# A change to a kernel

A Trainium2 kernel in Tile for eight cores. Each change is traced through the code before it is run; then its result is given, and at the end why.

## The inputs

From the reference program:

~~~python
D_MODEL = 1024
BATCH = 1
SEQ = 1024
DEPTH = 2
GRID_W = 64
RET_HEADS = 4
RET_DK = 128
RET_DV = 128
RET_CHUNK = 128
NA_HEADS = 8
NA_DH = 64
NA_KH = 8
NA_KW = 16
GQA_HEADS = 8
GQA_KV_HEADS = 2
GQA_DH = 64
Q_BLOCK = 128
ROPE_THETA = 10000.0
RMS_EPS = 1e-6
LN_EPS = 1e-5
RET_W = RET_HEADS * RET_DV
NA_W = NA_HEADS * NA_DH
GQA_W = GQA_HEADS * GQA_DH
GQA_KV_W = GQA_KV_HEADS * GQA_DH
IN_SEGMENTS = (
    ("ret_q", RET_HEADS * RET_DK, False),
    ("ret_k", RET_HEADS * RET_DK, False),
    ("ret_v", RET_W, True),
    ("ret_z", RET_W, False),
    ("na_q", NA_W, False),
    ("na_k", NA_W, False),
    ("na_v", NA_W, True),
    ("na_z", NA_W, False),
    ("gqa_q", GQA_W, False),
    ("gqa_k", GQA_KV_W, False),
    ("gqa_v", GQA_KV_W, True),
    ("gqa_z", GQA_W, False),
    ("gate_a", D_MODEL, False),
    ("gate_b", D_MODEL, False),
    ("gate_c", D_MODEL, False),
)
D_IN = sum(s for _, s, _ in IN_SEGMENTS)
~~~

The reference program's inputs, by name, type and shape, before any split over the cores:

~~~text
x: bfloat16 [1, 1024, 1024]
w_in: bfloat16 [2, 1024, 8448]
ret_theta_fwd: bfloat16 [2, 4]
ret_theta_bwd: bfloat16 [2, 4]
ret_gn_gain: bfloat16 [2, 512]
na_rpb: bfloat16 [2, 8, 15, 31]
gqa_q_norm: bfloat16 [2, 64]
gqa_k_norm: bfloat16 [2, 64]
w_branch_a: bfloat16 [2, 512, 1024]
w_branch_b: bfloat16 [2, 512, 1024]
w_branch_c: bfloat16 [2, 512, 1024]
w_out: bfloat16 [2, 1024, 1024]
ln_gain: bfloat16 [2, 1024]
ln_bias: bfloat16 [2, 1024]
~~~

## The kernel

This version passes the check below.

~~~python
import contextlib
import math
import numpy as np
import concourse.bass as bass
from concourse import mybir
from concourse.masks import make_identity
from concourse.kernels.custom_comms.mesh import tile_mesh_allgather_device, tile_mesh_alltoall_device
BF = mybir.dt.bfloat16
F16 = mybir.dt.float16
F32 = mybir.dt.float32
I32 = mybir.dt.int32
ALU = mybir.AluOpType
ACTF = mybir.ActivationFunctionType
X = mybir.AxisListType.X
ET = mybir.EngineType
G8 = [list(range(8))]
ALL = ("core_a", "core_b", "hbm")
DEPTH = 2
L = 1024
D = 1024
ALPHA = (2.0 * DEPTH) ** 0.25
NEG = -1.0e30
SCR = 128.0 ** -0.5
SEG = {}
_o = 0
for _n, _s in (("rq", 512), ("rk", 512), ("rv", 512), ("rz", 512), ("nq", 512), ("nk", 512), ("nv", 512),
               ("nz", 512), ("cq", 512), ("ck", 128), ("cv", 128), ("cz", 512), ("ga", 1024), ("gb", 1024), ("gc", 1024)):
    SEG[_n] = _o
    _o += _s
KB0 = [0, 0, 0, 1, 2, 3, 4, 4]
NKB = [4, 4, 5, 5, 5, 5, 4, 4]
QI = [[i for i in range(8) if KB0[i] <= kb < KB0[i] + NKB[i]] for kb in range(8)]
POFF = [sum(len(QI[j]) for j in range(kb)) for kb in range(9)]
def input_shard_spec():
    return {
        "x": (None, ALL, None),
        "na_rpb": (None, ALL, None, None),
        "ret_theta_fwd": (None, ("core_a", "core_b")),
        "ret_theta_bwd": (None, ("core_a", "core_b")),
        "ret_gn_gain": (None, ("core_a", "core_b")),
    }
def _tables():
    t = np.arange(L, dtype=np.float32)
    inv = 1.0 / (10000.0 ** np.linspace(0.0, 1.0, 64, dtype=np.float32))
    ang = t[:, None] * inv[None, :]
    c, s = np.cos(ang), np.sin(ang)
    lay = lambda a: np.ascontiguousarray(a.reshape(-1, 128, a.shape[-1]).transpose(1, 0, 2)).astype(np.float32)
    half = np.zeros((2, 128, 1040), np.float32)
    for h in range(2):
        half[h, :, 0:256] = lay(c[512 * h:512 * h + 512]).reshape(128, 256)
        half[h, :, 256:512] = lay(s[512 * h:512 * h + 512]).reshape(128, 256)
        tl = np.arange(512, dtype=np.float32)
        dq = 512 - tl if h == 0 else tl + 1
        dk = 511 - tl if h == 0 else tl
        half[h, :, 528:1040] = dq[None, :]
        half[h, :, 512:516] = dk.reshape(4, 128).T
        half[h, :, 516] = h
        half[h, :, 517] = 1 - h
    n = 16
    iax = 10000.0 ** (-np.arange(n, dtype=np.float32) / n)
    row, col = np.floor(t / 64), t % 64
    a = np.concatenate([row[:, None] * iax, col[:, None] * iax], -1)
    ac, as_ = np.cos(a), np.sin(a)
    g = lay(np.concatenate([ac, ac, -as_, as_], -1))
    gk = np.zeros((8, 128, 2, 128), np.float32)
    for p in range(8):
        b = 4 * (p % 2) + 2 * ((p // 2) % 2)
        gk[p] = g[:, b:b + 2]
    q = np.arange(64)
    cs = np.clip(q - 8, 0, 48)
    k = np.arange(64)
    ok = (k[None] >= cs[:, None]) & (k[None] < cs[:, None] + 16)
    cm = np.where(ok, 0.0, NEG).astype(np.float32)
    flip = np.zeros((128, 128), np.float32)
    for p in range(128):
        flip[p, 64 * (p // 64) + 63 - p % 64] = 1.0
    cm = np.concatenate([np.concatenate([cm[::-1], cm[::-1]], 0), flip], 1)
    return half, g, gk, cm
def kernel(tc, ins, outs):
    nc = tc.nc
    pid = nc.partition_id()
    half_np, g_np, gk_np, cm_np = _tables()
    half_d = nc.inline_tensor(half_np, "t_half")
    g_d = nc.inline_tensor(g_np, "t_g")
    gk_d = nc.inline_tensor(gk_np, "t_gk")
    cm_d = nc.inline_tensor(cm_np, "t_cm")
    scr = nc.dram_tensor("rpb_scr", [15, DEPTH, 160], BF)
    w_in = ins["w_in"]
    rh = pid // 2
    kvh = pid // 4
    half = pid % 2
    mate = (pid // 2) * 2 + 1 - pid % 2
    qoff = ((pid // 2) % 2) * 2
    with contextlib.ExitStack() as es:
        P1 = es.enter_context(tc.sbuf_pool(name="const", bufs=1))
        PW = es.enter_context(tc.sbuf_pool(name="wts", bufs=1))
        PA = es.enter_context(tc.sbuf_pool(name="act", bufs=1))
        P2 = es.enter_context(tc.sbuf_pool(name="work", bufs=2))
        PSB = es.enter_context(tc.psum_pool(name="psb", bufs=4))
        PSM = es.enter_context(tc.psum_pool(name="psm", bufs=2))
        PSA = es.enter_context(tc.psum_pool(name="psa", bufs=2))
        def big():
            return PSB.tile([128, 512], F32, tag="big", name="big")
        def mm():
            return PSM.tile([128, 512], F32, tag="mm", name="mm")
        def warm(n, lhsT, rhs):
            ps = mm()
            for _ in range(n):
                nc.tensor.matmul(ps[:], lhsT=lhsT, rhs=rhs, start=True, stop=True)
        def acc(shape, dt=F32):
            return PSA.tile(shape, dt, tag="acc", name="acc")
        def load_w1(l, gate=None):
            wr = w_in[l].rearrange("(k p) c -> p k c", p=128)
            wn = PW.tile([128, 8, 128], BF, tag="wn", name="wn")
            wret = PW.tile([128, 8, 512], BF, tag="wret", name="wret")
            wkv = PW.tile([128, 8, 128], BF, tag="wkv", name="wkv")
            ws = PW.tile([128, 8, 256], BF, tag="ws", name="ws")
            def ld(dst, off, n, idx):
                nc.sync.dma_start(out=dst, in_=wr[:, :, bass.ds(idx * n + off, n)])
            def first():
                ld(wn[:, :, 0:64], SEG["nq"], 64, pid)
                ld(wn[:, :, 64:128], SEG["nk"], 64, pid)
            def second():
                if gate is not None:
                    nc.scalar.copy(wkv[0:1, 0, :].rearrange("p (j c) -> p j c", j=2)[:, :, 0:1], gate[0:1, 1, 3, 124:126].unsqueeze(2))
                ld(wkv[:, :, 0:64], SEG["ck"], 64, kvh)
                ld(wkv[:, :, 64:128], SEG["cv"], 64, kvh)
                if gate is not None:
                    nc.scalar.copy(wret[0:1, 0, :].rearrange("p (j c) -> p j c", j=4)[:, :, 0:1], gate[0:1, 1, 3, 124:128].unsqueeze(2))
                for j, n in enumerate(("rq", "rk", "rv", "rz")):
                    ld(wret[:, :, 128 * j:128 * j + 128], SEG[n], 128, rh)
            def third():
                if gate is not None:
                    nc.scalar.copy(ws[0:1, 0, :].rearrange("p (j c) -> p j c", j=4)[:, :, 0:1], gate[0:1, 1, 3, 124:128].unsqueeze(2))
                for j, n in enumerate(("cq", "nv", "nz", "cz")):
                    ld(ws[:, :, 64 * j:64 * j + 64], SEG[n], 64, pid)
            return (wn, wret, wkv, ws), (first, second, third)
        def load_w2(l):
            wr = w_in[l].rearrange("(k p) c -> p k c", p=128)
            wg = PW.tile([128, 8, 3, 128], BF, tag="wg", name="wg")
            for j in range(3):
                nc.sync.dma_start(out=wg[:, :, j, :], in_=wr[:, :, bass.ds(pid * 128 + SEG["ga"] + 1024 * j, 128)])
            wxa = PW.tile([128, 4, 128], BF, tag="wxa", name="wxa")
            nc.sync.dma_start(out=wxa[:], in_=ins["w_branch_a"][l].rearrange("(h d) c -> d h c", d=128)[:, :, bass.ds(pid * 128, 128)])
            wx = [wxa]
            for n in ("w_branch_b", "w_branch_c"):
                t = PW.tile([128, 8, 128], BF, tag="wx" + n[-1], name="wx")
                for a in range(2):
                    nc.sync.dma_start(out=t[64 * a:64 * a + 64], in_=ins[n][l].rearrange("(h d) c -> d h c", d=64)[:, :, bass.ds(pid * 128, 128)])
                wx.append(t)
            return wg, wx
        def load_wo(l, gate):
            wo = PA.tile([128, 8, 1024], BF, tag="wo", name="wo")
            nc.scalar.copy(wo[0:1].rearrange("p (q k) c -> p q k c", q=2)[:, :, 0, 0:1], gate)
            for q in range(2):
                nc.sync.dma_start(out=wo[:, 4 * q:4 * q + 4, :], in_=ins["w_out"][l][q * 512:q * 512 + 512, :].rearrange("(k p) c -> p k c", p=128))
            return wo
        def rsqrt(v, n, tag):
            y = P2.tile([128, n], F32, tag=tag + "y", name="y")
            t = P2.tile([128, n], F32, tag=tag + "t", name="t")
            nc.vector.tensor_scalar(out=y[:].bitcast(I32), in0=v.bitcast(I32), scalar1=-0.5, scalar2=1597463007.0, op0=ALU.mult, op1=ALU.add)
            for _ in range(2):
                nc.vector.tensor_tensor(out=t[:], in0=y[:], in1=y[:], op=ALU.mult)
                nc.vector.scalar_tensor_tensor(out=t[:], in0=t[:], scalar=-0.5, in1=v, op0=ALU.mult, op1=ALU.mult)
                nc.vector.scalar_tensor_tensor(out=y[:], in0=t[:], scalar=1.5, in1=y[:], op0=ALU.add, op1=ALU.mult)
            return y
        def bc(ap, shape):
            return ap.to_broadcast(shape)
        def gather_x(src, gb):
            xo = PA.tile([128, 2, 4, 128], BF, tag="xo", name="xo")
            for h in range(2):
                pt = acc([128, 4, 128], BF)
                for k in range(4):
                    nc.tensor.transpose(pt[:, k, :], src[:, (4 * h + k) * 128:(4 * h + k + 1) * 128], ident[:])
                if gb is None:
                    if h == 0:
                        nc.vector.tensor_copy(xo[:, h], pt[:])
                    else:
                        nc.scalar.copy(xo[:, h], pt[:])
                else:
                    for k in range(4):
                        g, b = gb[0][:, 4 * h + k:4 * h + k + 1], gb[1][:, 4 * h + k:4 * h + k + 1]
                        if h == 0:
                            nc.vector.tensor_scalar(out=xo[:, h, k, :], in0=pt[:, k, :], scalar1=g, scalar2=b, op0=ALU.mult, op1=ALU.add)
                        else:
                            nc.scalar.activation(xo[:, h, k, :], pt[:, k, :], ACTF.Identity, bias=b, scale=g)
            xa = PA.tile([128, 2, 8, 4, 128], BF, tag="xa", name="xa")
            xav = [xa[:, h].rearrange("p r k c -> p r (k c)") for h in range(2)]
            with tc.collective(replica_groups=G8, shared_outs=xav, sems=2) as cc:
                incs = []
                for h in range(2):
                    incs.append(cc.remote_dma_broadcast_einops(xav[h], xo[:, h].rearrange("p k c -> p (k c)"), remote_sem=cc.sems[h], repeat="R p f -> S p R f"))
                for h in range(2):
                    cc.wait_inc(cc.sems[h], incs[h], acquire=[xav[h]])
            return xa, xo
        def load_gq():
            gq = PA.tile([128, 8, 128], F32, name="gq", tag="gq")
            nc.sync.dma_start(out=gq[:], in_=g_d[:])
            return gq
        def load_ln(l):
            t = P1.tile([128, 2, D], BF, name="lgb", tag="lgb")
            nc.sync.dma_start(out=t[:, 0, :], in_=ins["ln_gain"][l].partition_broadcast(128))
            nc.sync.dma_start(out=t[:, 1, :], in_=ins["ln_bias"][l].partition_broadcast(128))
            return t
        def na_tables(l):
            tm = tts[l]
            nc.gpsimd.tensor_tensor(out=tm[:], in0=tts[l][:], in1=bc(cmt[:, 0:64].unsqueeze(1), [128, 16, 64]), op=ALU.add)
            bi = P2.tile([128, 10, 64], BF, name="bi", tag="bi")
            nc.vector.tensor_copy(bi[:], tm[:, 3:13, :])
            nc.vector.memset(bi[64:128, 0, :], NEG)
            nc.vector.memset(bi[0:64, 8, :], NEG)
            nc.vector.memset(bi[:, 9, :], NEG)
            return tm, bi
        def gqa_tables(l):
            g32 = P1.tile([128, 2, 2, 64], F32, name="g32", tag="g32")
            nc.vector.tensor_scalar(out=g32[:, 0, 0, :], in0=qkg[:, l, 0, :], scalar1=0.125, scalar2=None, op0=ALU.mult)
            nc.vector.tensor_copy(g32[:, 1, 0, :], qkg[:, l, 1, :])
            nc.vector.tensor_copy(g32[:, :, 1, 0:32], g32[:, :, 0, 32:64])
            nc.vector.tensor_copy(g32[:, :, 1, 32:64], g32[:, :, 0, 0:32])
            gk = P2.tile([128, 2, 128], F32, name="gk", tag="gk", bufs=1)
            nc.gpsimd.tensor_tensor(out=gk[:], in0=gkt[:], in1=bc(g32[:, 1].rearrange("p t c -> p (t c)").unsqueeze(1), [128, 2, 128]), op=ALU.mult)
            gq = gqs[0] if l == 0 else load_gq()
            nc.gpsimd.tensor_tensor(out=gq[:], in0=gq[:], in1=bc(g32[:, 0].rearrange("p t c -> p (t c)").unsqueeze(1), [128, 8, 128]), op=ALU.mult)
            return gq, gk
        with tc.manual_schedule(engines={ET.DVE, ET.Pool, ET.Activation, ET.SP, ET.PE}):
            xrow = PA.tile([128, D], BF, name="xrow", tag="xnb")
            nc.sync.dma_start(out=xrow[:], in_=ins["x"][0])
            ident = P1.tile([128, 128], BF, name="ident")
            make_identity(nc, ident[:])
            pad = P1.tile([15, DEPTH, 160], BF, name="pad")
            nc.vector.memset(pad[:], 0.0)
            nc.sync.dma_start(out=pad[:, :, 48:79], in_=ins["na_rpb"][:, 0].rearrange("l r c -> r l c"))
            th = P1.tile([128, 2, DEPTH], BF, name="th")
            for j, n in enumerate(("ret_theta_fwd", "ret_theta_bwd")):
                nc.sync.dma_start(out=th[:, j, :], in_=ins[n].rearrange("l o -> (o l)").partition_broadcast(128))
            qTn = PA.tile([128, L], BF, name="qTn")
            kTn = PA.tile([128, L], BF, name="kTn")
            qTg = PA.tile([128, L], BF, name="qTg")
            kTg = PA.tile([128, L], BF, name="kTg")
            xa, xo0 = gather_x(xrow, None)
            W1, parts = load_w1(0, xo0)
            parts[0]()
            nc.sync.dma_start(out=scr[:], in_=pad[:])
            parts[1]()
            htab = P1.tile([128, 528], F32, name="htab")
            nc.sync.dma_start(out=htab[:], in_=half_d[bass.ds(half, 1)].rearrange("o p c -> (o p) c")[:, 0:528])
            qkg = P1.tile([128, DEPTH, 2, 64], BF, name="qkg")
            for j, n in enumerate(("gqa_q_norm", "gqa_k_norm")):
                nc.sync.dma_start(out=qkg[:, :, j, :], in_=ins[n][:, :].flatten().partition_broadcast(128).rearrange("p (l c) -> p l c", l=DEPTH))
            gkt = P1.tile([128, 2, 128], F32, name="gkt")
            nc.sync.dma_start(out=gkt[:], in_=gk_d[bass.ds(pid, 1)].rearrange("o p r c -> (o p) r c"))
            cmt = P1.tile([128, 192], F32, name="cmt")
            nc.sync.dma_start(out=cmt[:], in_=cm_d[:])
            gnb = P1.tile([128, DEPTH, 128], BF, name="gnb")
            nc.sync.dma_start(out=gnb[:], in_=ins["ret_gn_gain"][:, :].flatten().partition_broadcast(128).rearrange("p (l c) -> p l c", l=DEPTH))
            tts = []
            def load_tt(l):
                tt = P1.tile([128, 16, 64], BF, name="tt", tag=f"tt{l}")
                nc.gpsimd.memset(tt[:], 0.0)
                for a in range(2):
                    s_ = bass.AP(scr, 160 * l, [[1, 64], [160 * DEPTH, 15], [1, 64]])
                    nc.sync.dma_start(out=tt[64 * a:64 * a + 64, a:a + 15, :], in_=s_)
                tts.append(tt)
            load_tt(0)
            gqs = [load_gq()]
            parts[2]()
            stg = PA.tile([128, 3, 896], F32, tag="pTn", name="stg")
            dq = PA.tile([128, 512], F32, tag="yb", name="dq")
            nc.sync.dma_start(out=dq[:], in_=half_d[bass.ds(half, 1)].rearrange("o p c -> (o p) c")[:, 528:1040])
            W2 = load_w2(0)
            load_tt(1)
            lgT = P1.tile([128, 2, 8], BF, name="lgT")
            nc.sync.dma_start(out=lgT[:, 0], in_=ins["ln_gain"][0].rearrange("(k p) -> p k", p=128), allow_slow_non_contiguous=True)
            nc.sync.dma_start(out=lgT[:, 1], in_=ins["ln_bias"][0].rearrange("(k p) -> p k", p=128), allow_slow_non_contiguous=True)
            lgb0 = load_ln(0)
            th32 = P1.tile([128, 2, DEPTH], F32, name="th32")
            nc.vector.tensor_copy(th32[:], th[:])
            tabs = P1.tile([128, 2, DEPTH], F32, name="tabs")
            nc.vector.tensor_scalar(out=tabs[:], in0=th32[:], scalar1=-1.0, scalar2=None, op0=ALU.mult)
            nc.vector.tensor_tensor(out=tabs[:], in0=tabs[:], in1=th32[:], op=ALU.min)
            nc.scalar.activation(tabs[:], tabs[:], ACTF.Exp)
            nc.scalar.activation(tabs[:], tabs[:], ACTF.Ln, bias=1.0)
            lw = P1.tile([128, 2, DEPTH], F32, name="lw")
            nc.vector.tensor_scalar(out=lw[:], in0=th32[:], scalar1=0.0, scalar2=None, op0=ALU.min)
            nc.vector.tensor_tensor(out=lw[:], in0=lw[:], in1=tabs[:], op=ALU.subtract)
            lwn = P1.tile([128, 2, DEPTH], F32, name="lwn")
            nc.vector.tensor_scalar(out=lwn[:], in0=lw[:], scalar1=-1.0, scalar2=None, op0=ALU.mult)
            dif = stg[:, 2, :]
            nc.gpsimd.iota(dif, pattern=[[1, 896]], base=-384, channel_multiplier=-1, allow_small_or_imprecise_dtypes=True)
            vt = PA.tile([128, 2, 8, 66], BF, name="vt")
            nc.gpsimd.memset(vt[:, :, :, 64:66], 2.0)
            for t in (qTn, kTn, qTg, kTg):
                nc.gpsimd.memset(t[64:128, :], 0.0)
            nc.gpsimd.memset(kTn[64:65, :], 1.0)
            nc.gpsimd.memset(kTg[64:65, :], 1.0)
            ax = PA.tile([128, D], F32, tag="ax", name="ax")
            nc.gpsimd.tensor_scalar(out=ax[:], in0=xrow[:], scalar1=ALPHA, scalar2=None, op0=ALU.mult)
            def strip_table(l):
                st = P2.tile([128, 896], BF, name="strip", tag="strip")
                e = stg
                nc.vector.tensor_scalar(out=e[:, 0], in0=dif, scalar1=0.0, scalar2=lw[:, 0, l:l + 1], op0=ALU.max, op1=ALU.mult)
                nc.vector.tensor_scalar(out=e[:, 1], in0=dif, scalar1=0.0, scalar2=lwn[:, 1, l:l + 1], op0=ALU.min, op1=ALU.mult)
                nc.vector.scalar_tensor_tensor(out=e[:, 0], in0=e[:, 0], scalar=math.log(SCR), in1=e[:, 1], op0=ALU.add, op1=ALU.add)
                nc.scalar.activation(st[:], e[:, 0], ACTF.Exp)
                return st
            strips = [strip_table(l) for l in range(DEPTH)]
        hc = htab[:, 516:517]
        nh = htab[:, 517:518]
        cosr = htab[:, 0:256].rearrange("p (r c) -> p r c", r=4)
        sinr = htab[:, 256:512].rearrange("p (r c) -> p r c", r=4)
        lk = P1.tile([128, DEPTH], F32, name="lk")
        lq = P1.tile([128, DEPTH], F32, name="lq")
        flip = P1.tile([128, 128], BF, name="flip")
        def rate_tables():
            nc.vector.tensor_scalar(out=lk[:], in0=lw[:, 1], scalar1=hc, scalar2=None, op0=ALU.mult)
            nc.vector.scalar_tensor_tensor(out=lk[:], in0=lw[:, 0], scalar=nh, in1=lk[:], op0=ALU.mult, op1=ALU.add)
            nc.vector.tensor_scalar(out=lq[:], in0=lw[:, 0], scalar1=hc, scalar2=None, op0=ALU.mult)
            nc.vector.scalar_tensor_tensor(out=lq[:], in0=lw[:, 1], scalar=nh, in1=lq[:], op0=ALU.mult, op1=ALU.add)
            nc.vector.tensor_copy(flip[:], cmt[:, 64:192])
        def wk_tables(l):
            wk = P2.tile([128, 4], F32, name="wk", tag="wk")
            nc.scalar.activation(wk[:], htab[:, 512:516], ACTF.Exp, scale=lk[:, l:l + 1])
            gnh = P2.tile([128, 128], F32, name="gnh", tag="gnh")
            nc.vector.tensor_scalar(out=gnh[:], in0=gnb[:, l, :], scalar1=0.5, scalar2=None, op0=ALU.mult)
            return wk, gnh
        def wq_table(l):
            wq = P2.tile([128, 512], BF, name="wq", tag="wq")
            e = stg
            nc.vector.tensor_scalar(out=e[:, l, 0:512], in0=dq[:], scalar1=lq[:, l:l + 1], scalar2=math.log(SCR), op0=ALU.mult, op1=ALU.add)
            nc.scalar.activation(wq[:], e[:, l, 0:512], ACTF.Exp)
            return wq
        def qk_norm_rope(dst, rawv, table, n):
            sq = P2.tile([128, n, 64], F32, tag=("rt2" if n == 8 else "sq2"), name="sq")
            nc.scalar.activation(sq[:], rawv, ACTF.Square)
            ss = P2.tile([128, n], F32, tag=f"ss{n}", name="ss")
            nc.vector.tensor_reduce(out=ss[:], in_=sq[:], axis=X, op=ALU.add)
            nc.vector.tensor_scalar(out=ss[:], in0=ss[:], scalar1=1.0 / 64.0, scalar2=1e-6, op0=ALU.mult, op1=ALU.add)
            t2 = P2.tile([128, n, 64], F32, tag=("rt2" if n == 8 else "sq2"), name="t2")
            nc.vector.tensor_tensor(out=t2[:, :, 0:32], in0=rawv[:, :, 32:64], in1=table[:, :, 64:96], op=ALU.mult)
            nc.vector.tensor_tensor(out=t2[:, :, 32:64], in0=rawv[:, :, 0:32], in1=table[:, :, 96:128], op=ALU.mult)
            t1 = P2.tile([128, n, 64], F32, tag=("rt1" if n == 8 else "t12"), name="t1")
            nc.vector.tensor_tensor(out=t1[:], in0=rawv, in1=table[:, :, 0:64], op=ALU.mult)
            nc.vector.tensor_tensor(out=t1[:], in0=t1[:], in1=t2[:], op=ALU.add)
            rs_ = rsqrt(ss[:], n, f"rg{n}")
            nc.vector.tensor_tensor(out=dst, in0=t1[:], in1=bc(rs_[:].unsqueeze(2), [128, n, 64]), op=ALU.mult)
        def send_o(src_rows, n, tag):
            pt = acc([128, n, 128], BF)
            for j in range(n):
                nc.tensor.transpose(pt[:, j, :], src_rows[:, 128 * j:128 * j + 128], ident[:])
            oT = P2.tile([128, n, 128], BF, tag="oT" + tag, name="oT", bufs=1)
            nc.scalar.copy(oT[:], pt[:])
            og = PA.tile([128, 8, n * 128], BF, tag={"a": "oga", "b": "sraw", "c0": "kva", "c1": "gq"}[tag], name="og")
            tile_mesh_allgather_device(tc, og[:], oT[:].rearrange("p j c -> p (j c)"), "R p f -> S p R f", replica_groups=G8)
            return og
        for l in range(DEPTH):
            wn, wret, wkv, ws = W1
            wg, wx = W2
            def xl(r, k):
                return xa[:, k // 4, r, k % 4, :]
            def xr(h, k):
                return xa[:, k // 4, 4 * h:4 * h + 4, k % 4, :]
            GQ, GK = gqa_tables(l)
            xav = xa[:].rearrange("p h r k c -> p h r (k c)")
            xq = PA.tile([128, 2, 2, 512], BF, tag="sT", name="xq")
            xh = PA.tile([128, 2, 4, 512], BF, tag="xh", name="xh")
            for q in range(2):
                nc.vector.tensor_copy(xq[:, q], xav[:, q, bass.ds(half * 4 + qoff, 2), :])
                nc.vector.tensor_copy(xh[:, q], xav[:, q, bass.ds(half * 4, 4), :])
            pns = [mm(), mm()]
            for q in range(2):
                for hh in range(2):
                    for k in range(4 * q, 4 * q + 4):
                        nc.tensor.matmul(pns[hh][:], lhsT=wn[:, k, :], rhs=xr(hh, k), start=(k == 0), stop=(k == 7))
            pk = acc([128, 2, 128])
            for r in range(2):
                for k in range(8):
                    nc.tensor.matmul(pk[:, r, :], lhsT=xq[:, k // 4, r, 128 * (k % 4):128 * (k % 4) + 128], rhs=wkv[:, k, :], start=(k == 0), stop=(k == 7))
            nc.vector.memset(qTn[64:65, :], 0.0)
            nc.vector.memset(qTg[64:65, :], 0.0)
            kvx = PA.tile([128, 384], BF, tag="kvx", name="kvx")
            kraw = P2.tile([128, 2, 64], F32, tag="kraw", name="kraw", bufs=1)
            nc.scalar.copy(kraw[:], pk[:, :, 0:64])
            nc.scalar.copy(kvx[:, 256:384].rearrange("p (r c) -> p r c", r=2), pk[:, :, 64:128])
            for hh in range(2):
                nc.scalar.mul(qTn[0:64, hh * 512:hh * 512 + 512], pns[hh][0:64, :], 0.125)
                nc.scalar.copy(kTn[0:64, hh * 512:hh * 512 + 512], pns[hh][64:128, :])
            qk_norm_rope(kvx[:, 128:256].rearrange("p (r c) -> p r c", r=2), kraw[:], GK, 2)
            strip = strips[l]
            if l == 0:
                rate_tables()
            wk, gnh = wk_tables(l)
            raw = PA.tile([128, 4, 512], F32, tag="raw", name="raw")
            rqk = PA.tile([128, 4, 2, 128], BF, tag="rqk", name="rqk")
            vr = PA.tile([128, 4, 128], BF, tag="vr", name="vr")
            kw = PA.tile([128, 4, 128], BF, tag="kw", name="kw")
            for r in range(4):
                pb = mm()
                for k in range(8):
                    nc.tensor.matmul(pb[:], lhsT=xh[:, k // 4, r, 128 * (k % 4):128 * (k % 4) + 128], rhs=wret[:, k, :], start=(k == 0), stop=(k == 7))
                nc.scalar.copy(raw[:, r, :], pb[:])
            for h in range(2):
                rr = slice(2 * h, 2 * h + 2)
                s4 = raw[:, rr, 0:256].rearrange("p r (s t c) -> p r s t c", s=2, t=2)
                t1 = P2.tile([128, 2, 2, 2, 64], F32, tag="rt1", name="rt1")
                t2 = P2.tile([128, 2, 2, 2, 64], F32, tag="rt2", name="rt2")
                for r in range(2):
                    cb = bc(cosr[:, 2 * h + r].unsqueeze(1), [128, 4, 64])
                    sb_ = bc(sinr[:, 2 * h + r].unsqueeze(1), [128, 2, 64])
                    nc.vector.tensor_tensor(out=t1[:, r].rearrange("p s t c -> p (s t) c"), in0=s4[:, r].rearrange("p s t c -> p (s t) c"), in1=cb, op=ALU.mult)
                    nc.vector.tensor_tensor(out=t2[:, r, :, 0, :], in0=s4[:, r, :, 1, :], in1=sb_, op=ALU.mult)
                    nc.vector.tensor_tensor(out=t2[:, r, :, 1, :], in0=s4[:, r, :, 0, :], in1=sb_, op=ALU.mult)
                d4 = rqk[:, rr].rearrange("p r s (t c) -> p (r s) t c", t=2)
                t1v = t1[:].rearrange("p r s t c -> p (r s) t c")
                t2v = t2[:].rearrange("p r s t c -> p (r s) t c")
                nc.vector.tensor_tensor(out=d4[:, :, 0, :], in0=t1v[:, :, 0, :], in1=t2v[:, :, 0, :], op=ALU.subtract)
                nc.vector.tensor_tensor(out=d4[:, :, 1, :], in0=t1v[:, :, 1, :], in1=t2v[:, :, 1, :], op=ALU.add)
            nc.scalar.copy(vr[:], raw[:, :, 256:384])
            szr = PA.tile([128, 4, 128], F32, tag="szr", name="szr")
            zg = P2.tile([128, 4, 128], F32, tag="on", name="zg", bufs=1)
            nc.scalar.activation(szr[:], raw[:, :, 384:512], ACTF.Tanh, scale=0.5)
            nc.gpsimd.tensor_tensor(out=zg[:], in0=raw[:, :, 384:512], in1=bc(gnh[:].unsqueeze(1), [128, 4, 128]), op=ALU.mult)
            nc.vector.scalar_tensor_tensor(out=szr[:], in0=szr[:], scalar=1.0, in1=zg[:], op0=ALU.add, op1=ALU.mult)
            nc.vector.tensor_tensor(out=kw[:], in0=rqk[:, :, 1, :], in1=bc(wk[:].unsqueeze(2), [128, 4, 128]), op=ALU.mult)
            pS = acc([128, 128])
            for r in range(4):
                nc.tensor.matmul(pS[:], lhsT=kw[:, r, :], rhs=vr[:, r, :], start=(r == 0), stop=(r == 3))
            nc.scalar.copy(kvx[:, 0:128], pS[:])
            kva = PA.tile([128, 8, 384], BF, tag="kva", name="kva")
            tile_mesh_allgather_device(tc, kva[:], kvx[:], "R p f -> S p R f", replica_groups=G8)
            TM, BI = na_tables(l)
            nm = P2.tile([128, 8], BF, tag="nm", name="nm")
            nm2 = P2.tile([128, 4], BF, tag="nm2", name="nm2")
            bif = BI[:].rearrange("p m c -> p (m c)")
            for i in range(8):
                ps = big()
                k0 = KB0[i] * 128
                bt = bif if 2 <= i <= 5 else TM[:, 2 * (KB0[i] - i) + 7:2 * (KB0[i] - i) + 15, :].rearrange("p m c -> p (m c)")
                nc.tensor.matmul(ps[:], lhsT=qTn[:, i * 128:i * 128 + 128], rhs=kTn[:, k0:k0 + 512], start=True, stop=False)
                nc.tensor.matmul(ps[:], lhsT=flip[:], rhs=bt[:, 0:512], start=False, stop=True)
                nc.vector.tensor_reduce(out=nm[:, i:i + 1], in_=ps[:], axis=X, op=ALU.max, negate=True)
            ps = big()
            for i in range(2, 6):
                k0 = KB0[i] * 128 + 512
                po = ps[:, (i - 2) * 64:(i - 2) * 64 + 64]
                nc.tensor.matmul(po, lhsT=qTn[:, i * 128:i * 128 + 128], rhs=kTn[:, k0:k0 + 64], start=True, stop=False)
                nc.tensor.matmul(po, lhsT=flip[:], rhs=bif[:, 512:576], start=False, stop=True)
            nc.vector.tensor_reduce(out=nm2[:], in_=ps[:, 0:256].rearrange("p (i c) -> p i c", i=4), axis=X, op=ALU.max, negate=True)
            nc.vector.tensor_tensor(out=nm[:, 2:6], in0=nm[:, 2:6], in1=nm2[:], op=ALU.min)
            kTr = PA.tile([128, 4, 128], BF, tag="kTr", name="kTr")
            qTr = PA.tile([128, 4, 128], BF, tag="qTr", name="qTr")
            qTw = PA.tile([128, 512], BF, tag="qTw", name="qTw")
            for s, dst in ((1, kTr), (0, qTr)):
                pt = acc([128, 4, 128], BF)
                for r in range(4):
                    nc.tensor.transpose(pt[:, r, :], rqk[:, r, s, :], ident[:])
                nc.scalar.copy(dst[:], pt[:])
            if l == 0:
                wqs = [wq_table(0), wq_table(1)]
            wq = wqs[l]
            nc.vector.tensor_tensor(out=qTw[:], in0=qTr[:].rearrange("p r c -> p (r c)"), in1=wq[:], op=ALU.mult)
            sraw = PA.tile([128, 8, 256], F32, tag="sraw", name="sraw")
            sz = PA.tile([128, 8, 128], BF, tag="sz", name="sz")
            for r2 in range(4):
                pa = mm()
                pav = pa[:].rearrange("p (r c) -> p r c", r=2)
                for j in range(2):
                    for k in range(8):
                        nc.tensor.matmul(pav[:, j, :], lhsT=xl(2 * r2 + j, k), rhs=ws[:, k, :], start=(k == 0), stop=(k == 7))
                nc.scalar.copy(sraw[:, 2 * r2:2 * r2 + 2, :], pav)
            nc.vector.tensor_copy(vt[:, 0, :, 0:64], sraw[:, :, 64:128])
            wo = load_wo(l, sraw[0:1, 6:8, 0:1])
            for h in range(2):
                hs = slice(4 * h, 4 * h + 4)
                tz = P2.tile([128, 4, 128], F32, tag="rt1", name="tz")
                nc.scalar.activation(tz[:], sraw[:, hs, 128:256], ACTF.Tanh, scale=0.5)
                nc.vector.scalar_tensor_tensor(out=sz[:, hs, :], in0=tz[:], scalar=1.0, in1=sraw[:, hs, 128:256], op0=ALU.add, op1=ALU.mult)
            sT = PA.tile([128, 4, 512], BF, tag="sT", name="sT")
            for kb in range(4):
                ps = mm()
                nc.tensor.matmul(ps[:], lhsT=kTr[:, kb, :], rhs=qTr[:].rearrange("p r c -> p (r c)"), start=True, stop=True)
                o0 = 384 - 128 * kb
                nc.vector.tensor_tensor(out=sT[:, kb, :], in0=ps[:], in1=strip[:, o0:o0 + 512], op=ALU.mult)
            S_o = PA.tile([128, 1, 128], BF, tag="S_o", name="S_o")
            nc.vector.tensor_copy(S_o[:], kva[:, bass.ds(mate, 1), 0:128])
            po = acc([128, 4, 128])
            for i in range(4):
                for kb in range(4):
                    nc.tensor.matmul(po[:, i, :], lhsT=sT[:, kb, i * 128:i * 128 + 128], rhs=vr[:, kb, :], start=(kb == 0), stop=False)
                nc.tensor.matmul(po[:, i, :], lhsT=qTw[:, i * 128:i * 128 + 128], rhs=S_o[:, 0, :], start=False, stop=True)
            st6 = P2.tile([128, 4, 6], F32, tag="st6", name="st6")
            mv = P2.tile([128, 4, 2], F32, tag="mv", name="mv")
            for i in range(4):
                nc.vector.bn_stats(st6[:, i, :], po[:, i, :])
                nc.vector.bn_aggr(mv[:, i, :], st6[:, i, :])
            ve = P2.tile([128, 4], F32, tag="ve", name="ve")
            nc.vector.tensor_scalar(out=ve[:], in0=mv[:, :, 1], scalar1=1e-5, scalar2=None, op0=ALU.add)
            rr_ = rsqrt(ve[:], 4, "rr")
            on = P2.tile([128, 4, 128], F32, tag="on", name="on", bufs=1)
            for i in range(4):
                nc.vector.tensor_scalar(out=on[:, i, :], in0=po[:, i, :], scalar1=mv[:, i, 0:1], scalar2=rr_[:, i:i + 1], op0=ALU.subtract, op1=ALU.mult)
            sa = PA.tile([128, 4, 128], BF, tag="sa", name="sa")
            nc.vector.tensor_tensor(out=sa[:], in0=on[:], in1=szr[:], op=ALU.mult)
            Oa = send_o(sa[:].rearrange("p r c -> p (r c)"), 4, "a")
            gqr = PA.tile([128, 8, 64], BF, tag="gqr", name="gqr")
            qk_norm_rope(gqr[:], sraw[:, :, 0:64], GQ, 8)
            pt = acc([64, 8, 128], BF)
            for r in range(8):
                nc.tensor.transpose(pt[:, r, :], gqr[:, r, :], ident[:])
            nc.scalar.copy(qTg[0:64, :].rearrange("p (r c) -> p r c", r=8), pt[:])
            kg = PA.tile([128, 4, 128], BF, tag="kg", name="kg")
            nc.vector.tensor_copy(kg[:], kva[:, bass.ds(kvh * 4, 4), 128:256])
            nc.vector.tensor_copy(vt[:, 1, :, 0:64].rearrange("p (s r) c -> p s r c", r=2), kva[:, bass.ds(kvh * 4, 4), 256:384].rearrange("p s (r c) -> p s r c", r=2))
            pt = acc([64, 8, 128], BF)
            for r in range(8):
                nc.tensor.transpose(pt[:, r, :], kg[:, r // 2, 64 * (r % 2):64 * (r % 2) + 64], ident[:])
            nc.scalar.copy(kTg[0:64, :].rearrange("p (r c) -> p r c", r=8), pt[:])
            for hh in range(2):
                pr = acc([128, 512])
                for j in range(4):
                    i = hh * 4 + j
                    nc.tensor.matmul(pr[:, j * 128:j * 128 + 128], lhsT=bc(nm[:, i:i + 1], [128, 128]), rhs=ident[:], start=True, stop=True)
                nc.scalar.copy(qTn[64:65, hh * 512:hh * 512 + 512], pr[64:65, :])
            ng2 = P2.tile([128, 8, 2], BF, tag="ng2", name="ng2")
            ng = P2.tile([128, 8], BF, tag="ng", name="ng")
            pTn = PA.tile([128, 36, 128], BF, tag="pTn", name="pTn")
            FL = [(kb, i) for kb in range(8) for i in QI[kb]]
            def gqa_max(i, c):
                ps = big()
                nc.tensor.matmul(ps[:], lhsT=qTg[:, i * 128:i * 128 + 128], rhs=kTg[:, c * 512:c * 512 + 512], start=True, stop=True)
                nc.vector.tensor_reduce(out=ng2[:, i, c:c + 1], in_=ps[:], axis=X, op=ALU.max, negate=True)
            def na_exp(t):
                ps = big()
                blocks = FL[4 * t:4 * t + 4]
                for kb in sorted({b[0] for b in blocks}):
                    js = [j for j in range(4) if blocks[j][0] == kb]
                    i0, j0, n = blocks[js[0]][1], js[0], len(js)
                    nc.tensor.matmul(ps[:, 128 * j0:128 * (j0 + n)], lhsT=kTn[:, kb * 128:kb * 128 + 128], rhs=qTn[:, i0 * 128:(i0 + n) * 128], start=True, stop=False)
                    for j in js:
                        i = blocks[j][1]
                        d = kb - i
                        bt = BI[:, 2 * (d + 2):2 * (d + 2) + 2, :] if 2 <= i <= 5 else TM[:, 2 * d + 7:2 * d + 9, :]
                        nc.tensor.matmul(ps[:, j * 128:j * 128 + 128], lhsT=bt.rearrange("p m c -> p (m c)"), rhs=flip[:], start=False, stop=(j == js[-1]))
                nc.scalar.activation(pTn[:, 4 * t:4 * t + 4, :], ps[:].rearrange("p (j c) -> p j c", c=128), ACTF.Exp)
            for t in range(9):
                na_exp(t)
                for m in range((4 * t + 2) // 3, min((4 * t + 6) // 3, 12)):
                    gqa_max(m // 2, m % 2)
            nc.vector.tensor_tensor(out=ng[:, 0:4], in0=ng2[:, 0:4, 0], in1=ng2[:, 0:4, 1], op=ALU.min)
            sb = PA.tile([128, 8, 64], BF, tag="sb", name="sb")
            for hh in range(2):
                po = acc([128, 4, 66])
                for j in range(4):
                    i = hh * 4 + j
                    for kb in range(KB0[i], KB0[i] + NKB[i]):
                        nc.tensor.matmul(po[:, j, 0:65], lhsT=pTn[:, POFF[kb] + QI[kb].index(i), :], rhs=vt[:, 0, kb, 0:65], start=(kb == KB0[i]), stop=(kb == KB0[i] + NKB[i] - 1))
                rd = P2.tile([128, 4], F32, tag="rd", name="rd")
                nc.vector.reciprocal(rd[:], po[:, :, 64])
                for j in range(4):
                    i = hh * 4 + j
                    nc.vector.scalar_tensor_tensor(out=sb[:, i, :], in0=po[:, j, 0:64], scalar=rd[:, j:j + 1], in1=sz[:, i, 0:64], op0=ALU.mult, op1=ALU.mult)
            Ob = send_o(sb[:].rearrange("p r c -> p (r c)"), 4, "b")
            scb = PA.tile([128, 8, 64], BF, tag="scb", name="scb")
            Oc = []
            pTs, pos = [None, None], [None, None]
            def put_max(hh):
                pr = acc([128, 512])
                for j in range(4):
                    nc.tensor.matmul(pr[:, j * 128:j * 128 + 128], lhsT=bc(ng[:, 4 * hh + j:4 * hh + j + 1], [128, 128]), rhs=ident[:], start=True, stop=True)
                nc.scalar.copy(qTg[64:65, hh * 512:hh * 512 + 512], pr[64:65, :])
                pTs[hh] = PA.tile([128, 8, 512], BF, tag=("xh", "raw")[hh], name="pT")
            def gqa_exp(hh, kb):
                ps = big()
                nc.tensor.matmul(ps[:], lhsT=kTg[:, kb * 128:kb * 128 + 128], rhs=qTg[:, hh * 512:hh * 512 + 512], start=True, stop=True)
                nc.scalar.activation(pTs[hh][:, kb, :], ps[:], ACTF.Exp)
            def gqa_pv(hh, kb):
                if kb == 0:
                    pos[hh] = acc([128, 4, 66])
                for j in range(4):
                    nc.tensor.matmul(pos[hh][:, j, 0:65], lhsT=pTs[hh][:, kb, j * 128:j * 128 + 128], rhs=vt[:, 1, kb, 0:65], start=(kb == 0 and j == 0), stop=(kb == 7 and j == 3))
            def gqa_send(hh):
                po = pos[hh]
                rd = P2.tile([128, 4], F32, tag="rd", name="rd")
                nc.vector.reciprocal(rd[:], po[:, :, 64])
                for j in range(4):
                    i = hh * 4 + j
                    nc.vector.scalar_tensor_tensor(out=scb[:, i, :], in0=po[:, j, 0:64], scalar=rd[:, j:j + 1], in1=sz[:, i, 64:128], op0=ALU.mult, op1=ALU.mult)
                Oc.append(send_o(scb[:, 4 * hh:4 * hh + 4, :].rearrange("p r c -> p (r c)"), 2, f"c{hh}"))
            put_max(0)
            for kb in range(8):
                gqa_exp(0, kb)
                if kb < 4:
                    gqa_max(6 + kb // 2, kb % 2)
            nc.vector.tensor_tensor(out=ng[:, 4:8], in0=ng2[:, 4:8, 0], in1=ng2[:, 4:8, 1], op=ALU.min)
            put_max(1)
            for kb in range(8):
                gqa_exp(1, kb)
                gqa_pv(0, kb)
            gqa_send(0)
            for kb in range(8):
                gqa_pv(1, kb)
            gqa_send(1)
            tg = PA.tile([128, 3, 8, 128], F16, tag="tg", name="tg")
            for b in range(3):
                for hh in range(2):
                    pg = mm()
                    for k in range(8):
                        nc.tensor.matmul(pg[:], lhsT=wg[:, k, b, :], rhs=xr(hh, k), start=(k == 0), stop=(k == 7))
                    nc.scalar.activation(tg[:, b, 4 * hh:4 * hh + 4, :], pg[:].rearrange("p (r c) -> p r c", r=4), ACTF.Tanh, scale=0.5)
            if l + 1 < DEPTH:
                W1, parts = load_w1(l + 1)
                for f in parts:
                    f()
            lgb = lgb0 if l == 0 else load_ln(l)
            ysum = PA.tile([128, 8, 128], F32, tag="sT", name="ysum")
            yb = PA.tile([128, 8, 128], F32, tag="yb", name="yb")
            py = [mm(), mm()]
            for h in range(4):
                for hf in range(2):
                    nc.tensor.matmul(py[hf][:], lhsT=wx[0][:, h, :], rhs=Oa[:, 2 * h + hf, :], start=(h == 0), stop=(h == 3))
            for hf in range(2):
                hs = slice(4 * hf, 4 * hf + 4)
                nc.vector.scalar_tensor_tensor(out=ysum[:, hs, :], in0=tg[:, 0, hs, :], scalar=1.0, in1=py[hf][:].rearrange("p (r c) -> p r c", r=4), op0=ALU.add, op1=ALU.mult)
            py = [mm(), mm()]
            for h in range(8):
                for a in range(2):
                    nc.tensor.matmul(py[a][:], lhsT=wx[1][64 * a:64 * a + 64, h, :], rhs=Ob[64 * a:64 * a + 64, h, :], start=(h == 0), stop=(h == 7))
            for a in range(2):
                par = lambda t: t.rearrange("p (j a) c -> p a j c", a=2)[:, a]
                nc.vector.scalar_tensor_tensor(out=par(yb[:]), in0=par(tg[:, 1]), scalar=1.0, in1=py[a][:].rearrange("p (j c) -> p j c", j=4), op0=ALU.add, op1=ALU.mult)
            nc.vector.tensor_tensor(out=ysum[:], in0=ysum[:], in1=yb[:], op=ALU.add)
            py = [big(), big()]
            yc = PA.tile([128, 8, 128], F32, tag="yb", name="yc")
            ys = PA.tile([128, 8, 128], BF, tag="ys", name="ys")
            for hh in range(2):
                for h in range(8):
                    for a in range(2):
                        nc.tensor.matmul(py[a][:, 256 * hh:256 * hh + 256], lhsT=wx[2][64 * a:64 * a + 64, h, :], rhs=Oc[hh][64 * a:64 * a + 64, h, :], start=(h == 0), stop=(h == 7))
                if hh == 0:
                    warm(4, scb[:, 4:6, :].rearrange("p r c -> p (r c)"), wo[:, 0, 0:512])
                else:
                    warm(8, Oc[1][:, 7, 0:128], wo[:, 0, 0:512])
                hs = slice(4 * hh, 4 * hh + 4)
                jp = lambda t: t.rearrange("p (j a) c -> p a j c", a=2)
                pyv = [t[:].rearrange("p (j c) -> p j c", j=4)[:, 2 * hh:2 * hh + 2, :] for t in py]
                for a in range(2):
                    nc.vector.scalar_tensor_tensor(out=jp(yc[:, hs])[:, a], in0=jp(tg[:, 2, hs])[:, a], scalar=1.0, in1=pyv[a], op0=ALU.add, op1=ALU.mult)
                nc.vector.tensor_tensor(out=ys[:, hs, :], in0=ysum[:, hs, :], in1=yc[:, hs, :], op=ALU.add)
            yr = PA.tile([128, 8, 128], BF, tag="yr", name="yr")
            tile_mesh_alltoall_device(tc, yr[:], ys[:], replica_groups=G8)
            hT = PA.tile([128, D], F32, tag="yb", name="hT")
            s6 = P2.tile([128, 2, 6], F32, tag="s6", name="s6")
            for nh_ in range(2):
                cs = slice(nh_ * 512, nh_ * 512 + 512)
                po = mm()
                for m in range(8):
                    nc.tensor.matmul(po[:], lhsT=yr[:, m, :], rhs=wo[:, m, cs], start=(m == 0), stop=(m == 7))
                nc.vector.scalar_tensor_tensor(out=hT[:, cs], in0=po[:], scalar=0.5, in1=ax[:, cs], op0=ALU.mult, op1=ALU.add)
                nc.vector.bn_stats(s6[:, nh_, :], hT[:, cs])
            mv = P2.tile([128, 2], F32, tag="mvl", name="mvl")
            nc.vector.bn_aggr(mv[:], s6[:].rearrange("p a b -> p (a b)"))
            ve = P2.tile([128, 1], F32, tag="vel", name="vel")
            nc.vector.tensor_scalar(out=ve[:], in0=mv[:, 1:2], scalar1=1e-5, scalar2=None, op0=ALU.add)
            rl = rsqrt(ve[:], 1, "rl")
            if l + 1 < DEPTH:
                xnb = PA.tile([128, D], BF, tag="xnb", name="xnb")
                nc.vector.tensor_scalar(out=xnb[:], in0=hT[:], scalar1=mv[:, 0:1], scalar2=rl[:], op0=ALU.subtract, op1=ALU.mult)
                lgT32 = P1.tile([128, 2, 8], F32, name="lgT32")
                nc.vector.tensor_copy(lgT32[:], lgT[:])
                xa, _ = gather_x(xnb, (lgT32[:, 0], lgT32[:, 1]))
                W2 = load_w2(l + 1)
                nc.vector.tensor_scalar(out=hT[:], in0=hT[:], scalar1=mv[:, 0:1], scalar2=rl[:], op0=ALU.subtract, op1=ALU.mult)
                nc.gpsimd.tensor_tensor(out=hT[:], in0=hT[:], in1=lgb[:, 0, :], op=ALU.mult)
                nc.gpsimd.tensor_tensor(out=hT[:], in0=hT[:], in1=lgb[:, 1, :], op=ALU.add)
                ax = PA.tile([128, D], F32, tag="ax", name="ax")
                nc.gpsimd.tensor_scalar(out=ax[:], in0=hT[:], scalar1=ALPHA, scalar2=None, op0=ALU.mult)
            else:
                nc.vector.tensor_scalar(out=hT[:], in0=hT[:], scalar1=mv[:, 0:1], scalar2=rl[:], op0=ALU.subtract, op1=ALU.mult)
                nc.vector.tensor_tensor(out=hT[:], in0=hT[:], in1=lgb[:, 0, :], op=ALU.mult)
                ob = PA.tile([128, D], BF, tag="xnb", name="ob")
                nc.vector.tensor_tensor(out=ob[:], in0=hT[:], in1=lgb[:, 1, :], op=ALU.add)
                fin = PA.tile([128, 8, 1024], BF, tag="xa", name="fin")
                tile_mesh_allgather_device(tc, fin[:], ob[:], "R p f -> S p R f", replica_groups=G8)
                for q in range(4):
                    nc.sync.dma_start(out=outs[0][0, q * 256:q * 256 + 256, :].rearrange("(r p) f -> p r f", p=128), in_=fin[:, 2 * q:2 * q + 2, :])
~~~

## The check

Each version is built for the chip and then run in the instruction-level simulator with its race detector on. The run must end, and the outputs must be finite and agree with the reference within bounds. A version can fail by a data race, a semaphore race, a deadlock, NaN or inf, wrong values, a read of memory that it has not written, or a refusal by the build. The simulator fills memory that was never written with NaN and refuses most reads of bytes that still belong to an earlier tile. Tile gives a tile its slot at its first write; tiles of one tag take their slots in the order in which the code first writes them, while other ready work may be reordered; a deadlock over slots is found when the kernel is built.

## Change 1, to the kernel above

~~~diff
--- before.py
+++ after.py
@@ -163,6 +163,14 @@
                 nc.vector.tensor_tensor(out=t[:], in0=y[:], in1=y[:], op=ALU.mult)
                 nc.vector.scalar_tensor_tensor(out=t[:], in0=t[:], scalar=-0.5, in1=v, op0=ALU.mult, op1=ALU.mult)
                 nc.vector.scalar_tensor_tensor(out=y[:], in0=t[:], scalar=1.5, in1=y[:], op0=ALU.add, op1=ALU.mult)
+            return y
+        def prsqrt(v, n, tag, eps, scale=None):
+            y = P2.tile([128, n], F32, tag=tag + "y", name="y")
+            if scale is not None:
+                nc.vector.tensor_scalar(out=y[:], in0=v, scalar1=scale, scalar2=eps, op0=ALU.mult, op1=ALU.add)
+                nc.gpsimd.tensor_scalar(out=y[:], in0=y[:], scalar1=-0.5, scalar2=None, op0=ALU.pow)
+            else:
+                nc.gpsimd.tensor_scalar(out=y[:], in0=v, scalar1=eps, scalar2=-0.5, op0=ALU.add, op1=ALU.pow)
             return y
         def bc(ap, shape):
             return ap.to_broadcast(shape)
@@ -334,14 +342,15 @@
             nc.scalar.activation(sq[:], rawv, ACTF.Square)
             ss = P2.tile([128, n], F32, tag=f"ss{n}", name="ss")
             nc.vector.tensor_reduce(out=ss[:], in_=sq[:], axis=X, op=ALU.add)
-            nc.vector.tensor_scalar(out=ss[:], in0=ss[:], scalar1=1.0 / 64.0, scalar2=1e-6, op0=ALU.mult, op1=ALU.add)
+            if n == 8:
+                nc.vector.tensor_scalar(out=ss[:], in0=ss[:], scalar1=1.0 / 64.0, scalar2=1e-6, op0=ALU.mult, op1=ALU.add)
             t2 = P2.tile([128, n, 64], F32, tag=("rt2" if n == 8 else "sq2"), name="t2")
             nc.vector.tensor_tensor(out=t2[:, :, 0:32], in0=rawv[:, :, 32:64], in1=table[:, :, 64:96], op=ALU.mult)
             nc.vector.tensor_tensor(out=t2[:, :, 32:64], in0=rawv[:, :, 0:32], in1=table[:, :, 96:128], op=ALU.mult)
             t1 = P2.tile([128, n, 64], F32, tag=("rt1" if n == 8 else "t12"), name="t1")
             nc.vector.tensor_tensor(out=t1[:], in0=rawv, in1=table[:, :, 0:64], op=ALU.mult)
             nc.vector.tensor_tensor(out=t1[:], in0=t1[:], in1=t2[:], op=ALU.add)
-            rs_ = rsqrt(ss[:], n, f"rg{n}")
+            rs_ = rsqrt(ss[:], n, f"rg{n}") if n == 8 else prsqrt(ss[:], n, f"rg{n}", 1e-6, 1.0 / 64.0)
             nc.vector.tensor_tensor(out=dst, in0=t1[:], in1=bc(rs_[:].unsqueeze(2), [128, n, 64]), op=ALU.mult)
         def send_o(src_rows, n, tag):
             pt = acc([128, n, 128], BF)
@@ -492,9 +501,7 @@
             for i in range(4):
                 nc.vector.bn_stats(st6[:, i, :], po[:, i, :])
                 nc.vector.bn_aggr(mv[:, i, :], st6[:, i, :])
-            ve = P2.tile([128, 4], F32, tag="ve", name="ve")
-            nc.vector.tensor_scalar(out=ve[:], in0=mv[:, :, 1], scalar1=1e-5, scalar2=None, op0=ALU.add)
-            rr_ = rsqrt(ve[:], 4, "rr")
+            rr_ = prsqrt(mv[:, :, 1], 4, "rr", 1e-5)
             on = P2.tile([128, 4, 128], F32, tag="on", name="on", bufs=1)
             for i in range(4):
                 nc.vector.tensor_scalar(out=on[:, i, :], in0=po[:, i, :], scalar1=mv[:, i, 0:1], scalar2=rr_[:, i:i + 1], op0=ALU.subtract, op1=ALU.mult)
@@ -658,9 +665,7 @@
                 nc.vector.bn_stats(s6[:, nh_, :], hT[:, cs])
             mv = P2.tile([128, 2], F32, tag="mvl", name="mvl")
             nc.vector.bn_aggr(mv[:], s6[:].rearrange("p a b -> p (a b)"))
-            ve = P2.tile([128, 1], F32, tag="vel", name="vel")
-            nc.vector.tensor_scalar(out=ve[:], in0=mv[:, 1:2], scalar1=1e-5, scalar2=None, op0=ALU.add)
-            rl = rsqrt(ve[:], 1, "rl")
+            rl = prsqrt(mv[:, 1:2], 1, "rl", 1e-5)
             if l + 1 < DEPTH:
                 xnb = PA.tile([128, D], BF, tag="xnb", name="xnb")
                 nc.vector.tensor_scalar(out=xnb[:], in0=hT[:], scalar1=mv[:, 0:1], scalar2=rl[:], op0=ALU.subtract, op1=ALU.mult)
~~~

### Trace

1. The diff, hunk by hunk.
   - Hunk 1 ends `rsqrt` with its own `return y` and adds `prsqrt(v, n, tag, eps, scale=None)`. It allocates one P2 tile, tag `tag + "y"`, fp32 `[128, n]`, and issues one or two instructions ending on gpsimd with `ALU.pow`.
   - Hunk 2, in `qk_norm_rope`, makes the in-place scaling of `ss` conditional on `n == 8`, and selects `prsqrt` otherwise.
   - Hunk 3 removes `ve` and `rsqrt` for the retention norm and calls `prsqrt(mv[:, :, 1], 4, "rr", 1e-5)`.
   - Hunk 4 removes `vel` and `rsqrt` for the layer norm and calls `prsqrt(mv[:, 1:2], 1, "rl", 1e-5)`.
   - No PSUM bank, explicit semaphore or collective line is edited.

2. Does the inserted text leave `rsqrt` intact? The added first line is `return y` at function level, after the two-trip Newton loop. The context line `return y` that follows then closes `prsqrt`. `rsqrt` still returns its tile for `n == 8`, and `prsqrt` returns `y` on both branches. Each function sees `P2`, `nc` and `F32` from the enclosing kernel.

3. The `n == 2` path, called as `qk_norm_rope(kvx[...], kraw[:], GK, 2)`. `tensor_reduce` writes `ss` `[128, 2]`. The guarded tensor_scalar is skipped, so `ss` holds the raw sum of 64 squares. `prsqrt(ss[:], 2, "rg2", 1e-6, 1.0 / 64.0)` binds `eps=1e-6` and `scale=1/64`, so vector writes `y = ss/64 + 1e-6`, then gpsimd writes `y = y ** -0.5`. Was the scaling lost or applied twice? It is applied exactly once, and the final multiply reads `rs_[:].unsqueeze(2)` broadcast to `[128, 2, 64]`, as before.

4. The `n == 8` path: `qk_norm_rope(gqr[:], sraw[:, :, 0:64], GQ, 8)`. The guard is true, `ss` becomes `ss/64 + 1e-6` in place, and the conditional expression picks `rsqrt(ss[:], 8, "rg8")`. Python evaluates only the chosen arm, so no `prsqrt` tile is made. This path produces the same instructions as before.

5. The retention norm. For i = 0, 1, 2, 3 `bn_aggr` writes `mv[:, i, :]`, two fp32 words each: mean at 0, variance at 1. `mv[:, :, 1]` is `[128, 4]` with a step of two fp32 elements, starting 4 bytes into the tile. That is a multiple of the element size and dim 0 steps one row, so the operand fits the alignment and partition rules. The gpsimd instruction writes `(variance + 1e-5) ** -0.5` into a dense `[128, 4]`. The step is 8 bytes, so even the GPSIMD cost cliff for larger steps is not crossed. All four columns are written before use. `on` reads `rr_[:, i:i + 1]` for i from 0 to 3, all inside the tile.

6. The layer norm. `mv` is `[128, 2]`, `mv[:, 1:2]` the variance, and `y` is `[128, 1]`. `rl[:]` is then a per-partition scalar in `xnb`, in `hT`, and in the last layer's `hT`. Both layers go through the same line before the `if l + 1 < DEPTH`. The result is fp32, as is the other scalar `mv[:, 0:1]`, so the shared-dtype rule for two pointer scalars holds.

7. Is gpsimd allowed these operands? Every input is SBUF: `mv`, `ss` and `y` come from P2, a `sbuf_pool`-made pool. The PSUM tile `po` is read only by vector, so the Trainium skill's ban on GpSimd touching PSUM (page "PSUM — Partial Sum Buffer") is not met. Scalars are immediates. The printed code already issues `nc.gpsimd.tensor_scalar` with mult. The one new thing is `ALU.pow`: the Trainium skill does not say which engine's tensor_scalar accepts it, and no printed line uses it elsewhere. That leaves a residual risk of a refusal, which the printed lines neither show nor exclude.

8. Can pow give NaN or inf? The base is a mean of squares plus 1e-6, or a variance plus 1e-5. A sum of squares is nonnegative, and `bn_aggr` yields a variance for which tiny rounding below zero would have to exceed 1e-5. The bases are positive, at most giving 1e-6 ** -0.5 = 1000, finite. Argument order matters: tensor_scalar applies `in0 op scalar`, so with op0 add and op1 pow the form is `(in0 + eps) ** -0.5`, not -0.5 raised to something. The old add/mult uses, such as `scalar1=1.0 / 64.0, scalar2=1e-6, op0=mult, op1=add`, show the same left-to-right order. The result replaces a bit-trick estimate with two Newton steps, so a correct pow moves values by that estimate's residual only.

9. Cross-engine order. Vector writes `y` or `mv`, gpsimd reads it and writes `y`, vector reads it back. In-place `out=y[:], in0=y[:]` has equal input and output addresses, each element read before its own write. These are tile accesses outside any critical section, so dependencies are tracked and the semaphores generated for both directions. Does the warning about consecutive Pool instructions apply (GPSIMD Engine Reference)? Each core serves its own 16 partitions, and `y` is written and read partition for partition; its pow producer on Pool is followed by vector readers. No cross-core read exists. Neighbouring Pool work, `zg` and `na_tables` before, and the `hT` gain multiply after, touches other tiles.

10. Slots and deadlock. Tags `rg2y`, `rry` and `rly` existed through `rsqrt` with bufs 2. Each gets one tile per layer, so layers 0 and 1 take separate slots and no reuse wait arises. Tags `rg2t`, `rrt`, `rlt`, `ve` and `vel` disappear, so space shrinks. Pool now sits on the chain between `bn_aggr` and `on`; does an older Pool instruction wait for something later in that chain? `gq` and `gk` need tables and weights, `zg` needs `raw`, and `na_tables` needs `tts` and `cmt`: all precede `po`. In the tail, the gpsimd work on `hT` depends on `rl` and follows it. No cycle forms. The explicit removed instructions carried no hand-written waits.

11. `manual_schedule` listing `ET.Pool` closes after `strips`, before any `prsqrt` call, so the new instructions are placed by the normal scheduler.

12. Weighing: names, shapes, single scaling, positivity, memory placement and slots all close. The riskiest new access is the gpsimd read of strided `mv[:, :, 1]`, closed by the tracked `nc.vector.bn_aggr(mv[:, i, :], ...)` writes covering all four columns. The remaining doubt is acceptance of `ALU.pow` on gpsimd, a possible build refusal. The forecast is a pass.

Verdict before the run: it passes the check (chance of passing: 85 in 100).

### Result

The version was refused by the build.

~~~text
AssertionError: tensor_scalar on nc.gpsimd: op0=pow and op1=bypass must each be one of bypass, add, subtract, mult, max, min, is_equal, is_gt, is_ge, is_le, is_lt, the Pool engine's TENSOR_SCALAR op set (neuron-cc: NCC_IXCG966 "Instruction engine check failed (Pool)"; a bit-vector op pair is a Vector-engine-only form there, NCC_IBIR766). not_equal and the bit-vector ops run on nc.vector.tensor_scalar; divide, pow, mod and abs_max on neither engine's tensor_scalar
~~~

## Trying a fix

The build refuses a `tensor_scalar` on Pool with op0=pow and op1=bypass. That is the `scale` branch of `prsqrt`, first reached by `qk_norm_rope` with n = 2: its gpsimd line has `scalar2=None` and `op0=ALU.pow`, both added by the change. Step 7 left this open as a residual risk. The `else` branch holds the same slip as op1, used by the retention norm and the layer norm. The message bars pow from both engines' `tensor_scalar`, so moving it to vector cures nothing. A repair can build the inverse root from mult and add. Mending `prsqrt` covers all three calls: vector makes the printed bit-pattern seed, and Pool adds epsilon and runs two Newton steps, so the root stays mostly on Pool.

~~~diff
--- before.py
+++ after.py
@@ -167,9 +167,18 @@
         def prsqrt(v, n, tag, eps, scale=None):
             y = P2.tile([128, n], F32, tag=tag + "y", name="y")
+            t = P2.tile([128, n], F32, tag=tag + "t", name="t")
             if scale is not None:
-                nc.vector.tensor_scalar(out=y[:], in0=v, scalar1=scale, scalar2=eps, op0=ALU.mult, op1=ALU.add)
-                nc.gpsimd.tensor_scalar(out=y[:], in0=y[:], scalar1=-0.5, scalar2=None, op0=ALU.pow)
+                w = v
+                nc.gpsimd.tensor_scalar(out=w, in0=v, scalar1=scale, scalar2=eps, op0=ALU.mult, op1=ALU.add)
             else:
-                nc.gpsimd.tensor_scalar(out=y[:], in0=v, scalar1=eps, scalar2=-0.5, op0=ALU.add, op1=ALU.pow)
+                wt = P2.tile([128, n], F32, tag=tag + "w", name="wt")
+                w = wt[:]
+                nc.gpsimd.tensor_scalar(out=w, in0=v, scalar1=eps, scalar2=None, op0=ALU.add)
+            nc.vector.tensor_scalar(out=y[:].bitcast(I32), in0=w.bitcast(I32), scalar1=-0.5, scalar2=1597463007.0, op0=ALU.mult, op1=ALU.add)
+            for _ in range(2):
+                nc.gpsimd.tensor_tensor(out=t[:], in0=y[:], in1=y[:], op=ALU.mult)
+                nc.gpsimd.tensor_tensor(out=t[:], in0=t[:], in1=w, op=ALU.mult)
+                nc.gpsimd.tensor_scalar(out=t[:], in0=t[:], scalar1=-0.5, scalar2=1.5, op0=ALU.mult, op1=ALU.add)
+                nc.gpsimd.tensor_tensor(out=y[:], in0=t[:], in1=y[:], op=ALU.mult)
             return y
         def bc(ap, shape):
~~~

Every Pool operation in `prsqrt` is now mult or add, both in the message's list, and the values follow the two Newton steps of `rsqrt`. The work tags number eight, as before the change: y and t three times, and w twice in place of `ve` and `vel`. Tile orders the handovers between vector and Pool. The new risk is a fault elsewhere that the refusal hid, such as order on the longer Pool queue; it looks small. Chance of passing: 91 in 100.

The patched version passed the check.

The run confirms that `prsqrt` with only mult and add on gpsimd builds and meets the bounds; the patched version was not run on a chip. The patch cures the fault for the check and keeps most of the root on Pool. It gives up the one-step power: each call now takes nine gpsimd instructions and a vector seed. Whether the seed line could also run on gpsimd was not tested.

## Why change 1 failed

Each engine's `tensor_scalar` accepts a fixed set of operations, and pow is in neither vector's nor gpsimd's; the builder checks the instruction form before any value is computed, and the rule comes from its message. Before the change these lines were safe because the inverse root went through `rsqrt`: a bit-pattern estimate and Newton steps, all on vector and all made of mult and add.

On a chip. The build refuses this version, so no program exists and nothing reaches a chip.

The trace in hindsight. Step 7 reached the deciding place, that `ALU.pow` on gpsimd is new to the code, and then let the doubt stand as a residual risk. Step 12 named the same doubt again as the one that remained, and forecast a pass without anything that settled it.

Step 8 worked out the value of pow as though the instruction existed; acceptance had to come first. The printed code gave a warning: its own gpsimd `tensor_scalar` calls use only `op0=ALU.mult`, and the removed path had no power operation. The exact operation set is not printed before the message, so the code pointed to the suspicion rather than proving it.

The single scaling of step 3 and the slot count of step 10 hold.

To carry over. When a change gives an engine an ALU operation that the kernel has not used there in that instruction form, check that the operation is in the engine's set for that very form before checking shapes or values: here pow was refused in gpsimd's `tensor_scalar`, while the same root built from mult and add passed.
